# A change to a kernel

A Trainium2 kernel in Tile. Each change is traced through the code before it is run; then its result is given, and at the end why.

## The inputs

From the reference program:

~~~python
D_MODEL = 1024
BATCH = 1
SEQ = 512
DEPTH = 2
HEAD_DIM = 64
N_HEADS = D_MODEL // HEAD_DIM
SB_HEADS = N_HEADS // 2
NSA_HEADS = N_HEADS - SB_HEADS
NSA_KV_GROUPS = 2
FOX_HEADS = N_HEADS
CMP_LEN = 32
CMP_STRIDE = 16
SEL_LEN = 64
SEL_TOP = 16
WINDOW = 512
N_BRANCH = 3
Q_BLOCK = 128
ROPE_THETA = 500000.0
ROT_DIM = HEAD_DIM // 4
D_FF = 256 * ((8 * D_MODEL // 3 + 255) // 256)
CONV_WIDTH = 3
NORM_EPS = 1e-6
N_EVEN = (DEPTH + 1) // 2
N_ODD = DEPTH // 2
SB_W = SB_HEADS * HEAD_DIM
NSA_QW = NSA_HEADS * HEAD_DIM
NSA_KVW = NSA_KV_GROUPS * HEAD_DIM
EVEN_SPLITS = (SB_W, SB_W, SB_W, NSA_QW) + (NSA_KVW,) * 6 + (NSA_HEADS * N_BRANCH,)
EVEN_IN = sum(EVEN_SPLITS)
FOX_W = FOX_HEADS * HEAD_DIM
ODD_SPLITS = (FOX_W, FOX_W, FOX_W, FOX_HEADS)
ODD_IN = sum(ODD_SPLITS)
N_ATT_HEADS = 8
ATT_W = N_ATT_HEADS * HEAD_DIM
N_IDX_HEADS = 4
IDX_DIM = HEAD_DIM
INDEX_TOPK_MAX = 256
D_SSM = D_MODEL
SSM_HEAD_DIM = 64
N_SSM_HEADS = D_SSM // SSM_HEAD_DIM
N_GROUPS = 2
def setup_inputs(seed=0):
    out = dict(first_inputs(seed))
    for name, value in second_inputs(seed + 1).items():
        if name != "x":
            out[name + "_2"] = value
    return out
def setup_inputs(seed=0):
    import zlib
    import numpy as np
    out = dict(_drawn_inputs(seed))
    spreads = {}
    factors = {'attn_norm': 3.016,
     'ev_cmp_pos_k': 8.0,
     'ffn_conv_b': 3.983,
     'final_norm': 2.742,
     'b_ada_2': 2.801,
     'norm_g_2': 3.016,
     'conv_b_2': 8.0,
     'd_skip_2': 3.855,
     'ssm_norm_g_2': 4.88}
    for name, (base, spread) in spreads.items():
        noise = np.random.default_rng([zlib.crc32(name.encode()), seed]).standard_normal(out[name].shape)
        drawn = base * np.exp(spread * noise) if base else spread * noise
        out[name] = jnp.asarray(drawn.astype(out[name].dtype))
    for name, factor in factors.items():
        out[name] = (out[name] * factor).astype(out[name].dtype)
    return out
~~~

## The kernel

This version passes the check below. Parts that the changes do not touch are left out, as marked.

~~~python
from contextlib import ExitStack
import numpy as np
import concourse.bass as bass
import concourse.tile as tile
from concourse import mybir
F32 = mybir.dt.float32
F32R = mybir.dt.float32r
AF = mybir.ActivationFunctionType
OP = mybir.AluOpType
AX = mybir.AxisListType
ADD, SUB, MUL, MAX, MIN = OP.add, OP.subtract, OP.mult, OP.max, OP.min
BIG = 1.0e30
D = 1024
S = 512
# ... lines 15 to 18 left out
def _cols(v):
    return v.reshape(-1, 128).T
# ... lines 21 to 30 left out
def _constants():
# ... lines 32 to 35 left out
    out["ident"] = (p == c).astype(f)
# ... lines 37 to 39 left out
    mk[:, 384:] = np.where(c > p, f(BIG), f(0))
# ... lines 41 to 47 left out
    cm = np.where(16 * np.arange(32)[None, :] + 31 <= t, f(0), f(BIG)).astype(f)
# ... lines 49 to 52 left out
        inv = np.power(f(theta), -(np.arange(half, dtype=f) * f(2.0) / f(rot))).astype(f)
        ang = (pos.astype(f)[:, None] * inv[None, :]).astype(f)
        cs, sn = np.cos(ang).astype(f), np.sin(ang).astype(f)
        return np.concatenate([cs, cs], 1), np.concatenate([-sn, sn], 1)
    a, b = tables(np.arange(512), 500000.0, 16)
    out["ropea"] = np.concatenate([_tokmajor(a), _tokmajor(b)], 2).reshape(128, 128)
    a, b = tables(np.tile(16 * np.arange(32) + 31, 2), 500000.0, 16)
    out["ropec"] = np.concatenate([a, b], 1)
    a, b = tables(np.arange(512), 10000.0, 64)
    out["roped"] = np.concatenate([_tokmajor(a), _tokmajor(b)], 2).reshape(128, 512)
    return out
def _prep(inp):
    i = {k: np.asarray(v) for k, v in inp.items()}
    o = dict(_constants())
    o["xT"] = i["x"][0].T
    small = [("gA", _cols(i["attn_norm"][0])), ("gB", _cols(i["attn_norm"][1])),
             ("gF0", _cols(i["ffn_norm"][0])), ("gF1", _cols(i["ffn_norm"][1])),
             ("fn", _cols(i["final_norm"])), ("fg", _cols(i["final_g_2"])),
             ("gC", _cols(i["norm_g_2"][0])), ("gD", _cols(i["norm_g_2"][1])),
             ("cvec", _cols(i["c_2"][0])),
             ("bada0", _cols(i["b_ada_2"][0])), ("bada1", _cols(i["b_ada_2"][1]))]
# ... lines 74 to 85 stand in the diff
    sq, sk, sv, nq = (w[:, 512 * j:512 * (j + 1)] for j in range(4))
    kc, vc, ksl, vsl, kwn, vwn = (w[:, 2048 + 128 * j:2048 + 128 * (j + 1)] for j in range(6))
    g = w[:, 2816:2840]
    o["a_t"] = _tiles(np.concatenate(
        [np.concatenate([sq[:, 128 * p:128 * p + 128], sk[:, 128 * p:128 * p + 128]], 1) for p in range(4)]
        + [kc, vc], 1))
    groups = [sv[:, :256], sv[:, 256:]]
    for e in range(2):
        c = slice(64 * e, 64 * e + 64)
        groups += [nq[:, 256 * e:256 * e + 256], np.concatenate([ksl[:, c], kwn[:, c], vsl[:, c], vwn[:, c]], 1)]
    o["a_m"] = np.stack([_halves(np.concatenate([m, g[:, 4 * j:4 * j + 4]], 1)) for j, m in enumerate(groups)])
    o["a_pe"] = np.stack([i[n][0].reshape(16, 128).T for n in ("ev_cmp_pos_k", "ev_cmp_pos_v")])
    o["a_cw"] = np.stack([_rows(i[n][0]).reshape(128, 1024) for n in ("ev_cmp_w_k", "ev_cmp_w_v")])
    def out_halves(wo):
        r = _rows(wo).reshape(128, 2, 4, 4, 256)
        return r.transpose(1, 3, 0, 2, 4).reshape(2, 4, 128, 1024)
    o["a_o"] = out_halves(i["ev_w_out"][0])
    w = i["od_w_in"][0]
    q, k, v, f = w[:, :1024], w[:, 1024:2048], w[:, 2048:3072], w[:, 3072:]
    o["b_t"] = _tiles(np.concatenate(
        [np.concatenate([q[:, 128 * p:128 * p + 128], k[:, 128 * p:128 * p + 128]], 1) for p in range(8)], 1))
# ... lines 107 to 109 left out
    for l in range(2):
        w = i["ffn_w_in"][l]
        a, b = _tiles(w[:, :2816]), _tiles(w[:, 2816:])
        o[f"f_i{l}"] = np.stack([a, b], 1)
        w2 = i["ffn_w_out"][l]
        o[f"f_oa{l}"] = np.stack([_tiles(w2[:1024]), _tiles(w2[1024:2048])])
        o[f"f_ob{l}"] = _tiles(w2[2048:])
        w = i["w_in_2"][l]
        offs = np.cumsum([0, 512, 64, 64, 512, 256, 64, 4, 1024, 1536, 16, 1024, 1024])
        q, k, v, ga, qi, ki, wi, z, xbc, dt, gla, gls = (w[:, offs[j]:offs[j + 1]] for j in range(12))
        o[f"c_m0{l}"] = _halves(np.concatenate([qi, wi], 1))
        o[f"c_m1{l}"] = _halves(np.concatenate([ki, k, v, dt], 1))
        o[f"c_mq{l}"] = np.stack([_halves(q[:, :256]), _halves(q[:, 256:])])
        o[f"c_mz{l}"] = np.stack([_halves(z[:, 256 * j:256 * j + 256]) for j in range(4)])
        o[f"c_x{l}"] = _tiles(xbc)
        o[f"c_ga{l}"] = _tiles(ga)
        o[f"c_gla{l}"] = _tiles(gla)
        o[f"c_gls{l}"] = _tiles(gls)
        o[f"c_ba{l}"] = _tiles(i["w_branch_a_2"][l])
        o[f"c_bs{l}"] = out_halves(i["w_branch_s_2"][l])
        o[f"c_o{l}"] = _tiles(i["w_out_2"][l])
        o[f"ada{l}"] = i["w_ada_2"][l].reshape(8, 128, 3, 1024).transpose(0, 2, 1, 3)
    return {k: np.ascontiguousarray(v) for k, v in o.items()}
# ... lines 133 to 139 stand in the diff
class Core:
    def __init__(s, tc, ctx, a):
        s.tc, s.nc, s.a = tc, tc.nc, a
        e = ctx.enter_context
        s.const = e(tc.tile_pool(name="const", bufs=1))
        s.up = e(tc.tile_pool(name="up", bufs=1))
        s.wp = e(tc.tile_pool(name="wp", bufs=1))
        s.np = e(tc.tile_pool(name="np", bufs=1))
        s.dp = e(tc.tile_pool(name="dram", bufs=1, space=bass.MemoryType.DRAM))
        s.ps = e(tc.tile_pool(name="ps", bufs=1, space=bass.MemoryType.PSUM))
        s.consts()
    def pool(s, name, bufs=1, side="left"):
        return s.tc.tile_pool(name=name, bufs=bufs, side=side, reuse_waits="tile")
    def new_x(s):
        s.xes = ExitStack()
        p = s.xes.enter_context(s.pool("x", side="right"))
        s.x = [p.tile([128, S], F32, name=f"x{m}") for m in range(8)]
    def bank(s, tag, bufs=None):
        return s.ps.tile([128, 512], F32, tag=tag, name="ps_" + tag, bufs={"d": 3, "s": 2, "t": 2, "o": 1}[tag])
    def ctile(s, name, shape, dt=F32):
        return s.const.tile(shape, dt, name="c_" + name)
# ... lines 161 to 164 left out
    def consts(s):
# ... lines 166 to 171 left out
        sm = s.load("small", [128, NSMALL])
        s.sm = {n: sm[:, o:o + w] for n, (o, w) in SMALL.items()}
        s.ident = s.load("ident", [128, 128])
# ... lines 175 to 182 left out
        rv = s.a["rowv"]
        n = rv.shape[1]
        s.rowv = s.ctile("rowv", [128, n])
        nc.scalar.dma_start(s.rowv, bass.AP(tensor=rv.tensor, offset=rv.offset, ap=[[0, 128], [1, n]]))
# ... lines 187 to 202 left out
    def spread(s, h, rows):
        r = slice(64 * (h % 2), 64 * (h % 2) + 64)
        return s.oneh[r, h // 2], rows[r, :]
    def piece(s, src, n):
# ... lines 207 to 210 left out
        nc.sync.dma_start(ws[:, :n], src)
        nc.scalar.activation(wh[:, :n], ws[:, :n], AF.Copy)
        nc.vector.tensor_tensor(wl[:, :n], ws[:, :n], wh[:, :n].bitcast(F32), SUB)
# ... lines 214 to 219 left out
    def dense_t(s, src, xs, out=None, nm=1):
        nk = len(xs)
        n = 128 * nm
        wh, wl = s.piece(src, nk * n)
        outs = []
        for j in range(nm):
            o = s.bank("d")
            for q, (xh, xl) in enumerate(xs):
                w = slice(q * n + j * 128, q * n + j * 128 + 128)
                s.mm3(o, wh[:, w], wl[:, w], xh, xl, q == 0, q == nk - 1)
            outs.append(o)
        return outs[0] if nm == 1 else outs
# ... lines 232 to 241 left out
    def split(s, hi, lo, src, scale=None):
        nc = s.nc
        if scale is None:
            nc.scalar.activation(hi, src, AF.Copy)
            nc.vector.tensor_tensor(lo, src, hi.bitcast(F32), SUB)
        else:
            nc.scalar.activation(hi, src, AF.Copy, scale=scale)
            nc.vector.scalar_tensor_tensor(lo, src, scale, hi.bitcast(F32), op0=MUL, op1=SUB)
    def u(s):
        return list(zip(s.uh, s.ul))
    def sumsq(s, np, scale=None, tag="acc"):
        nc = s.nc
        acc = np.tile([128, S], F32, tag=tag, name="acc")
        for m in range(8):
            kw = {} if scale is None else {"scale": scale[:, m:m + 1]}
            if m == 0:
                nc.scalar.activation(acc, s.x[m], AF.Square, **kw)
            else:
                sq = np.tile([128, S], F32, tag="sq", name="sq", bufs=2)
                last = nc.scalar.activation(sq, s.x[m], AF.Square, **kw)
                nc.vector.tensor_tensor(acc, acc, sq, ADD)
# ... lines 263 to 269 left out
    def rsqrt(s, out, ss, n, tp, shape, tag, last=None):
# ... lines 271 to 276 left out
        s.after(pre, nc.scalar.activation(t, ss, AF.Ln, scale=1.0 / n, bias=s.eps[:p]))
        nc.scalar.activation(out, t, AF.Exp, scale=-0.5)
        nc.vector.tensor_tensor(t, out, out, MUL)
        nc.vector.scalar_tensor_tensor(t, ss, n * 1e-6, t, op0=ADD, op1=MUL)
        nc.vector.tensor_scalar(t, t, -0.5 / n, 1.5, op0=MUL, op1=ADD)
        nc.vector.tensor_tensor(out, out, t, MUL)
    def norm_late(s, g, tok=False):
        for m in range(8):
            s.split(s.uh[m], s.ul[m], s.x[m], s.sm[g][:, m:m + 1])
# ... lines 286 to 295 left out
    def norm_mod(s, l, fn):
        nc, mod = s.nc, s.mod[l]
        xs = s.dp.tile([8, 128, S], F32, name=f"xs{l}")
        with s.pool("nt", side="right") as p:
# ... lines 300 to 302 left out
            if fn is None:
                s.rsqrt(r1, s1, D, p, [128, S], "n", last)
                rr = r1
                for m in range(8):
                    nc.scalar.dma_start(xs[m], s.x[m])
            else:
                f = s.sm[fn]
# ... lines 310 to 319 left out
            for m in range(8):
                t = p.tile([128, S], F32, tag="hn", name="hn", bufs=2)
                nc.vector.scalar_tensor_tensor(t, s.x[m], cm[:, m:m + 1], rr, op0=MUL, op1=MUL)
                nc.scalar.activation(s.uh[m], t, AF.Identity, bias=mod[:, m:m + 1])
                nc.vector.scalar_tensor_tensor(s.ul[m], t, mod[:, m:m + 1], s.uh[m].bitcast(F32), op0=ADD, op1=SUB)
            if fn is not None:
                for m in range(8):
                    nc.vector.scalar_tensor_tensor(s.x[m], s.x[m], f[:, m:m + 1], r1, op0=MUL, op1=MUL)
                    nc.scalar.dma_start(xs[m], s.x[m])
        s.xes.close()
        return xs
    def norm_out(s, g):
        with s.pool("nt", side="right") as p:
# ... lines 333 to 335 left out
            for m in range(8):
                s.nc.vector.scalar_tensor_tensor(s.x[m], s.x[m], s.sm[g][:, m:m + 1], rb, op0=MUL, op1=MUL)
                (s.nc.sync, s.nc.scalar)[m % 2].dma_start(s.a["out"][m * 128:(m + 1) * 128, :], s.x[m])
    def add_x(s, m, o):
        s.nc.vector.tensor_tensor(s.x[m], s.x[m], o, ADD)
    def ffn(s, l, filler):
        nc = s.nc
        s.norm_late(f"gF{l}")
        cw = s.sm[f"fcw{l}"].rearrange("p (t w) -> p t w", w=4)
        with s.pool(f"ffn{l}", 2) as wk:
            gt = {}
            u = s.u()
            def pair(p):
                pa = s.dense_t(s.a[f"f_i{l}"][p, 0], u)
                pb = s.dense_t(s.a[f"f_i{l}"][p, 1], u)
                av = wk.tile([128, S], F32, tag="av", name="av")
                bv = wk.tile([128, S], F32, tag="bv", name="bv")
                cv = wk.tile([128, S], F32, tag="cv", name="cv")
                nc.vector.tensor_tensor(av, pa, s.rb, MUL)
                nc.scalar.activation(cv, av, AF.Identity, scale=cw[:, p, 2:3], bias=cw[:, p, 3:4])
                nc.vector.scalar_tensor_tensor(cv[:, 1:], av[:, :511], cw[:, p, 1:2], cv[:, 1:], op0=MUL, op1=ADD)
                nc.vector.scalar_tensor_tensor(cv[:, 2:], av[:, :510], cw[:, p, 0:1], cv[:, 2:], op0=MUL, op1=ADD)
                nc.vector.tensor_tensor(bv, pb, s.rb, MUL)
                nc.scalar.activation(cv, cv, AF.Silu)
                nc.vector.tensor_tensor(bv, bv, cv, MUL)
# ... lines 361 to 366 left out
            def out(grp):
                ks = [gt[p] for p in ((0, 8), (8, 16), (16, 22))[grp] and range(*((0, 8), (8, 16), (16, 22))[grp])]
                for m in range(8):
                    src = s.a[f"f_oa{l}"][grp, m] if grp < 2 else s.a[f"f_ob{l}"][m]
                    s.add_x(m, s.dense_t(src, ks))
# ... lines 372 to 382 left out
    def ada(s, l, pool):
# ... lines 384 to 387 left out
        if l == 0:
            s.csil = s.ctile("csil", [128, 8])
            nc.scalar.activation(s.csil, s.sm["cvec"], AF.Silu)
        acc = pool.tile([128, 3072], F32, name="adacc", tag="adacc")
        for k in range(8):
            for j in range(3):
# ... lines 394 to 398 left out
                else:
                    nc.vector.scalar_tensor_tensor(acc[:, c], ws[:, :1024], s.csil[:, k:k + 1], acc[:, c],
                                                   op0=MUL, op1=ADD)
# ... lines 402 to 405 left out
        nc.vector.tensor_tensor(mod, o[:, :24], s.sm[f"bada{l}"], ADD)
        nc.vector.scalar_tensor_tensor(mod[:, 8:16], mod[:, 8:16], 1.0, s.sm["gCD"[0] + "CD"[l]], op0=ADD, op1=MUL)
# ... lines 408 to 412 left out
    def smax_head(s, q, k, r, mask, V, O, first, last, gate=None, extra=None):
        nc, p = s.nc, s.hp
        mn = p.tile([128, 4], F32, tag="mn", name="mn", bufs=3)
        sm = p.tile([128, 4], F32, tag="smm", name="smm", bufs=3)
        P = []
        for i in range(4):
# ... lines 419 to 425 left out
            nc.vector.tensor_tensor_reduce(pt, b[:, :n], mask(i), 1.0, 3.0e38, ADD, MIN, mn[:, i:i + 1])
            nc.scalar.activation(pt, pt, AF.Exp, scale=-1.0, bias=mn[:, i:i + 1], accum_out=sm[:, i:i + 1])
            P.append(pt)
        rs = p.tile([128, 4], F32, tag="rcp", name="rcp", bufs=3)
        nc.vector.reciprocal(rs, sm)
# ... lines 431 to 434 left out
        for j in range(4):
            w = (4 - j) * 128
            b = s.bank("t")
            for i in range(j, 4):
                nc.tensor.transpose(b[:, (i - j) * 128:(i - j + 1) * 128], P[i][:, j * 128:(j + 1) * 128], s.ident)
# ... lines 440 to 444 left out
    def fold_out(s, O, dst):
# ... lines 446 to 448 left out
        nc.vector.tensor_tensor(dst, O[0:64, :], t, ADD)
    def sb_head(s, q, k, r, V, O):
        nc, p = s.nc, s.hp
        sp, A = {}, {}
        for i in (3, 2, 1, 0):
# ... lines 454 to 459 left out
            nc.scalar.activation(e[:, :w], e[:, :w], AF.Exp, scale=-1.0)
            nc.scalar.activation(e[:, :w], e[:, :w], AF.Ln, bias=s.one)
            nc.vector.scalar_tensor_tensor(e[:, :w], Z[:, :w], 0.0, e[:, :w], op0=MAX, op1=ADD)
            nc.gpsimd.affine_select(out=e[:, :128], in_=e[:, :128], compare_op=OP.is_gt, fill=0.0, base=0,
                                    pattern=[[1, 128]], channel_multiplier=-1)
# ... lines 465 to 467 left out
            sp[i] = (h, l)
            for j in range(3, i - 1, -1):
                T = s.ntri if j == i else s.nones
                o = Z[:, (j - i) * 128:w]
                nc.tensor.matmul(o, T, sp[j][0], start=False, stop=False, skip_group_check=True)
                nc.tensor.matmul(o, T, sp[j][1], start=False, stop=j == i, skip_group_check=True)
            a = s.wt("sba")
            nc.scalar.activation(a[:, :w], Z[:, :w], AF.Exp)
            nc.gpsimd.affine_select(out=a[:, :128], in_=a[:, :128], compare_op=OP.is_gt, fill=0.0, base=0,
                                    pattern=[[1, 128]], channel_multiplier=-1)
# ... lines 478 to 484 left out
    def rope16(s, p, x, nh, tab):
# ... lines 486 to 489 left out
        def tb(o, w):
            return tab[:, o:o + w].rearrange("p (h w) -> p h w", h=1).to_broadcast([n, nh, w])
# ... lines 492 to 494 left out
        nc.vector.tensor_tensor(x[:, :, 0:16], a, b, ADD)
    def vsplit(s, dst, src, scale):
        nh = dst.shape[1]
        s.split(dst[:, :, 0, :], dst[:, :, 1, :], src.rearrange("p (h d) -> p h d", h=nh), scale)
    def out_half(s, src, ks):
        for mp in range(4):
            o = s.dense_t(src[mp], ks, nm=2)
            s.add_x(2 * mp, o[0])
            s.add_x(2 * mp + 1, o[1])
    def layer_a(s):
# ... lines 505 to 508 left out
        with s.pool("la", 1) as p:
# ... lines 510 to 522 left out
            def qk_pair(src, j, sign):
                r = []
                for e, sc in ((0, sign * 0.125), (1, 1.0)):
                    o = s.dense_t(src[2 * j + e], u)
# ... lines 527 to 530 left out
                    r.append((h, l))
# ... lines 532 to 545 left out
            for pr in range(4):
                if pr % 2 == 0:
                    sv_chunk(pr // 2)
                q, k = qk_pair(a["a_t"], pr, 1.0)
                V = sv[pr // 2]
                def mk(b, pr=pr, q=q, k=k, V=V):
                    hh = (2 * pr + b) % 4
                    return lambda O: s.sb_head(q, k, slice(64 * b, 64 * b + 64),
                                               lambda i: V[:, i, hh].rearrange("p a d -> p (a d)"), O)
                ot.append(o_pair(f"sb{pr}", [mk(0), mk(1)]))
# ... lines 556 to 559 left out
            with s.pool("cmp", 1) as cp:
# ... lines 561 to 563 left out
                for e in range(2):
                    cw = cp.tile([128, 16, 64], F32, tag="cw", name="cw")
                    nc.sync.dma_start(cw.rearrange("p a b -> p (a b)"), a["a_cw"][e])
                    o = s.dense_t(a["a_t"][8 + e], u)
# ... lines 568 to 582 left out
                    for g in range(2):
                        nc.scalar.activation(cT[:, g], cs[:, g].to_broadcast([64, 4, 32]), AF.Identity, bias=pc)
                    if e == 0:
# ... lines 586 to 588 left out
                        nc.tensor.transpose(b[:64, :64], k0, s.ident[:64, :64])
# ... lines 590 to 594 left out
                        nc.tensor.transpose(b[:, :64], kt.rearrange("p a d -> p (a d)"), s.ident[:64, :64])
                        s.split(kch, kcl, b[:, :64])
                    else:
                        for g in range(2):
                            b = s.bank("t")
                            nc.tensor.transpose(b[:, :64], cT[:, g].rearrange("p a c -> p (a c)"), s.ident[:64, :64])
# ... lines 601 to 609 left out
            def to_heads(tk, e, scale=None):
                b = s.bank("t")
                for t in range(4):
                    nc.tensor.transpose(b[:, t * 128:(t + 1) * 128],
                                        tk[t][:, 2 * e:2 * e + 2, :].rearrange("p h d -> p (h d)"), s.ident)
                h, l = qk_tile(), qk_tile()
                s.split(h, l, b, scale)
                return h, l
            ot = []
            for g in range(2):
                tq, tkk = [], []
                V = p.tile([128, 4, 2, 2, 64], F32R, tag="V", name="V", bufs=2)
                def ev_q(t, o):
                    x = s.wt("tq", (128, 4, 64))
                    nc.scalar.activation(x, o[:, :256].rearrange("p (h d) -> p h d", h=4), AF.Copy, scale=rt[:, t:t + 1])
                    s.rope16(p, x, 4, s.ropea[:, 32 * t:32 * t + 32])
                    tq.append(x)
                def ev_k(t, o):
                    x = s.wt("tkk", (128, 4, 64))
                    for e in range(2):
                        nc.scalar.activation(x[:, e::2], o[:, :128].rearrange("p (h d) -> p h d", h=2), AF.Copy,
                                             scale=rt[:, t:t + 1])
                    s.rope16(p, x, 4, s.ropea[:, 32 * t:32 * t + 32])
                    tkk.append(x)
                    s.vsplit(V[:, t], o[:, 128:256], rt[:, t:t + 1])
                tok_chunk(2 + 2 * g, ev_q)
                qT = [to_heads(tq, pr, -0.125) for pr in range(2)]
# ... lines 637 to 640 left out
                nc.scalar.activation(gf, gates[:, :, 12 * g:12 * g + 12], AF.Exp, scale=-1.0)
                nc.vector.tensor_scalar(gf, gf, 1.0, None, op0=ADD)
                nc.vector.reciprocal(gf, gf)
                pc = []
                for i in range(4):
# ... lines 646 to 648 left out
                    cmk = s.cmask[:, 32 * i:32 * i + 32].rearrange("p (h c) -> p h c", h=1).to_broadcast([128, 2, 32])
                    for hb in range(2):
# ... lines 651 to 655 left out
                        nc.vector.tensor_tensor(w[:, hb::2], b[:, :64].rearrange("p (h c) -> p h c", h=2), cmk, ADD)
                    m4 = p.tile([128, 4, 1], F32, tag="m4", name="m4", bufs=2)
                    nc.vector.tensor_reduce(m4, w, op=MIN, axis=AX.X)
                    nc.vector.tensor_tensor(w, m4.to_broadcast([128, 4, 32]), w, SUB)
                    nc.scalar.activation(w, w, AF.Exp)
                    nc.vector.tensor_reduce(m4, w, op=ADD, axis=AX.X)
# ... lines 662 to 665 left out
                    nc.vector.tensor_tensor(w, w, m4.to_broadcast([128, 4, 32]), MUL)
                    pc.append(w)
                b = s.bank("t")
                for i in range(4):
                    nc.tensor.transpose(b[:, i * 128:(i + 1) * 128], pc[i].rearrange("p h c -> p (h c)"), s.ident)
                pcT = [s.wt("pcT", dt=F32R) for _ in "hl"]
                s.split(pcT[0], pcT[1], b)
                for pr in range(2):
                    def mk(b, pr=pr):
                        h = 2 * pr + b
                        r = slice(64 * b, 64 * b + 64)
                        c = slice(32 * h, 32 * h + 32)
                        def f(O):
# ... lines 679 to 681 left out
                            for e in range(2):
                                s.smax_head(qT[pr], kT[e], r, lambda i: s.mk[:, 384 - 128 * i:],
# ... lines 684 to 686 left out
                    ot.append(o_pair(f"nsa{g}{pr}", [mk(0), mk(1)]))
            es.close()
            s.out_half(a["a_o"][1], ot)
    def softplus(s, p, out, x, n, neg=False):
# ... lines 691 to 695 left out
        nc.scalar.activation(e, e, AF.Exp, scale=-1.0)
        nc.vector.tensor_scalar(uu, e, 1.0, None, op0=ADD)
        nc.vector.scalar_tensor_tensor(t, uu, -1.0, e, op0=ADD, op1=SUB)
# ... lines 699 to 701 left out
        nc.vector.tensor_tensor(e, e, t, SUB)
        nc.vector.tensor_scalar(t, x, -1.0 if neg else 1.0, 0.0, op0=MUL, op1=MAX)
        nc.vector.tensor_tensor(out, e, t, ADD)
    def bcast_rows(s, p, name, rows):
# ... lines 706 to 708 left out
        for o in (0, 64):
            nc.scalar.activation(c[o:o + 16, :], rows[0:16, :], AF.Copy)
            nc.vector.tensor_tensor(c[o + 32:o + 48, :], rows[0:16, :], c[0:16, :].bitcast(F32), SUB)
        return c
    def layer_b(s):
# ... lines 714 to 717 left out
        with s.pool("lb", 1) as p:
# ... lines 719 to 722 left out
            def v_chunk(j):
                v = p.tile([128, 4, 4, 2, 64], F32R, tag="V", name="V", bufs=2)
                Vs[j] = v
                def ev(t, o):
                    s.vsplit(v[:, t], o[:, :256], rt[:, t:t + 1])
                    if j == 0:
                        nc.vector.scalar_tensor_tensor(fl[:, t], o[:, 256:272], rt[:, t:t + 1], s.rowv[:, 0:16],
                                                       op0=MUL, op1=ADD)
# ... lines 731 to 736 left out
            def qk_pair(j):
                r = []
                for e, sc in ((0, -0.125), (1, 1.0)):
                    o = s.dense_t(a["b_t"][2 * j + e], u)
# ... lines 741 to 744 left out
                    r.append((h, l))
                return r
            ot = []
            for pr in range(8):
                if pr % 2 == 0:
                    v_chunk(pr // 2)
                if pr == 0:
# ... lines 752 to 756 left out
                        nc.tensor.matmul(b[:16, j * 128:], lf[:, 16 * j:16 * j + 16], s.tri[:, :512 - j * 128],
                                         start=j == 0, stop=j == 3)
                    cum = s.bcast_rows(p, "cum", b)
                q, k = qk_pair(pr)
                V = Vs[pr // 2]
                f = s.wt("of")
                for b in range(2):
                    h = 2 * pr + b
                    O = s.bank("o")
                    s.smax_head(q, k, slice(64 * b, 64 * b + 64), lambda i: s.mk[:, 384 - 128 * i:],
                                lambda j: V[:, j, h % 4].rearrange("p a d -> p (a d)"), O, True, True,
                                extra=s.spread(h, cum))
                    s.fold_out(O, f[64 * b:64 * b + 64, :])
                hh = p.tile([128, S], F32R, tag="oth", name="oth", bufs=5)
                ll = p.tile([128, S], F32R, tag="otl", name="otl", bufs=5)
                s.split(hh, ll, f)
                ot.append((hh, ll))
                if pr % 4 == 3:
                    s.out_half(a["b_o"][pr // 4], ot[-4:])
    def layer_c(s, l, fn=None):
        nc, a = s.nc, s.a
# ... lines 778 to 785 stand in the diff
            hw = p.tile([128, 12, 5], F32, name="hw")
            nc.vector.tensor_scalar(hw, scw, 0.5, None, op0=MUL)
            def rope(dst, src, nh, t):
                cs = s.roped[:, 128 * t:128 * t + 128]
                x = src.rearrange("p (h d) -> p h d", h=nh)
                b = p.tile([128, 4, 64], F32, tag="rp", name="rp", bufs=2)[:, :nh]
                def tb(o, w):
                    return cs[:, o:o + w].rearrange("p (h w) -> p h w", h=1).to_broadcast([128, nh, w])
                nc.vector.tensor_tensor(dst, x, tb(0, 64), MUL)
                nc.vector.tensor_tensor(b[:, :, 0:32], x[:, :, 32:64], tb(64, 32), MUL)
                nc.vector.tensor_tensor(b[:, :, 32:64], x[:, :, 0:32], tb(96, 32), MUL)
                nc.vector.tensor_tensor(dst, dst, b, ADD)
            qtok = [p.tile([128, 8, 64], F32, name=f"qtok{t}") for t in range(4)]
            kT = [p.tile([128, S], F32R, name=f"kT{e}") for e in "hl"]
            V = p.tile([128, 4, 2, 64], F32R, name="Vd")
            sel = {i: p.tile([128, (i + 1) * 128], F32, name=f"sel{i}") for i in (1, 2, 3)}
            dtr = p.tile([128, 4, 16], F32, name="dtr")
            ms = [p.tile([128, S], F32, name=f"ms{m}") for m in range(8)]
            with s.pool(f"ix{l}", 1) as ip:
                kitok, qitok = [], []
                wis = ip.tile([128, 4, 4], F32, name="wis")
                def ev1(t, o):
# ... lines 808 to 812 left out
                    kitok.append(x2)
                    s.split(V[:, t, 0], V[:, t, 1], o[:, 128:192])
                    nc.vector.tensor_tensor(dtr[:, t], o[:, 192:208], dtb, ADD)
                s.dense_m(a[f"c_m1{l}"], 208, ev1)
                kiT = [ip.tile([128, S], F32R, name=f"kiT{e}") for e in "hl"]
                for e, dst in ((0, kiT), (1, kT)):
                    b = s.bank("t")
                    for t in range(4):
                        nc.tensor.transpose(b[:, t * 128:(t + 1) * 128],
                                            kitok[t][:, e].rearrange("p h d -> p (h d)"), s.ident)
                    s.split(dst[0], dst[1], b)
                def ev0(t, o):
                    x = ip.tile([128, 4, 64], F32, name=f"qi{t}")
                    rope(x, o[:, 0:256], 4, t)
                    qitok.append(x)
# ... lines 828 to 830 left out
                for pr in range(2):
                    b = s.bank("t")
                    for t in range(4):
                        nc.tensor.transpose(b[:, t * 128:(t + 1) * 128],
                                            qitok[t][:, 2 * pr:2 * pr + 2, :].rearrange("p h d -> p (h d)"), s.ident)
                    h = ip.tile([128, S], F32R, name=f"qih{pr}")
                    lo = ip.tile([128, S], F32R, name=f"qil{pr}")
                    s.split(h, lo, b, 0.125)
                    qiT.append((h, lo))
                for i in (1, 2, 3):
                    n = (i + 1) * 128
                    sc = sel[i]
                    for h in range(4):
# ... lines 844 to 851 left out
                        else:
                            rl = ip.tile([128, S], F32, tag="rl", name="rl", bufs=2)
                            nc.scalar.activation(rl[:, :n], b[:, :n], AF.Relu)
                            nc.vector.scalar_tensor_tensor(sc, rl[:, :n], w, sc, op0=MUL, op1=ADD)
                    nc.gpsimd.affine_select(out=sc[:, n - 128:], in_=sc[:, n - 128:], compare_op=OP.is_ge, fill=-BIG,
                                            base=0, pattern=[[-1, 128]], channel_multiplier=1)
            SENT = -3.0e38
            def topk():
                for i in (1, 2, 3):
                    for _ in range(16):
                        m8 = p.tile([128, 8], F32, tag="m8", name="m8", bufs=2)
                        nc.vector.max(m8, sel[i])
                        nc.vector.match_replace(sel[i], m8, sel[i], SENT)
                        yield
                    nc.vector.tensor_scalar(sel[i], sel[i], SENT, BIG, op0=OP.not_equal, op1=MUL)
            tk = topk()
            def step(n=1):
                for _ in range(n):
                    next(tk, None)
            dt = p.tile([128, 64], F32, name="dt")
            s.softplus(p, dt, dtr.rearrange("p t h -> p (t h)"), 64)
            na = p.tile([128, 16], F32, name="na")
            nc.scalar.activation(na, alog, AF.Exp)
            adt = p.tile([128, 4, 16], F32, name="adt")
            nc.vector.scalar_tensor_tensor(adt, dt.rearrange("p (t h) -> p t h", h=16), -1.0,
                                           na.rearrange("p (t h) -> p t h", t=1).to_broadcast([128, 4, 16]),
                                           op0=MUL, op1=MUL)
            adf = adt.rearrange("p t h -> p (t h)")
            b = s.bank("t")
            nc.tensor.matmul(b[:, 0:64], s.tri[:, 0:128], adf, start=True, stop=True)
# ... lines 882 to 887 stand in the diff
            nc.vector.tensor_tensor(dst_, b[:, 64:128], acs, SUB)
            nc.scalar.activation(dst_, dst_, AF.Exp)
            cd = p.tile([128, 64], F32, name="cd")
            nc.scalar.activation(cd, b[:, 64:128], AF.Exp)
            b = s.bank("t")
            for c in range(4):
                nc.tensor.transpose(b[:16, c * 128:(c + 1) * 128], acs[:, 16 * c:16 * c + 16], s.ident)
            acr = s.bcast_rows(p, "acr", b)
            def q_chunk(j):
                def ev(t, o):
                    rope(qtok[t][:, 4 * j:4 * j + 4, :], o[:, 0:256], 4, t)
                s.dense_m(a[f"c_mq{l}"][j], 256, ev)
            def bc(v, c, h0, nh, w):
                return v[:, 16 * c + h0:16 * c + h0 + nh].rearrange("p (h w) -> p h w", w=1).to_broadcast([128, nh, w])
# ... lines 902 to 909 stand in the diff
                    return s.mk[:, 384:] if i == 0 else sel[i]
                def gate_s(m):
                    o = s.dense_t(a[f"c_gls{l}"][m], u)
# ... lines 913 to 927 stand in the diff
                            O = s.bank("o")
                            s.smax_head((qh, ql), kT, slice(64 * hb, 64 * hb + 64), smask,
                                        lambda j: V[:, j].rearrange("p a d -> p (a d)"), O, True, True)
                            s.fold_out(O, f[64 * hb:64 * hb + 64, :])
                        o = s.dense_t(a[f"c_ga{l}"][pr], u)
                        th = s.wt("gth")
                        nc.scalar.activation(th, o, AF.Tanh, scale=0.5)
                        nc.vector.scalar_tensor_tensor(th, th, 1.0, o, op0=ADD, op1=MUL)
                        nc.vector.scalar_tensor_tensor(f, f, 0.5, th, op0=MUL, op1=MUL)
                        h = op.tile([128, S], F32R, name=f"oah{pr}")
# ... lines 938 to 949 stand in the diff
                    for m in range(8):
                        o = s.dense_t(a[f"c_ba{l}"][m], oa)
                        th = sg[m]
                        nc.vector.scalar_tensor_tensor(th, th, 1.0, o, op0=ADD, op1=MUL)
                        nc.vector.tensor_tensor(th, ms[m], th, ADD)
                        h = ap.tile([128, S], F32R, name=f"mgh{m}")
                        lo = ap.tile([128, S], F32R, name=f"mgl{m}")
                        s.split(h, lo, th, 0.5)
                        mg.append((h, lo))
                    for m in range(8):
# ... lines 960 to 966 stand in the diff
        nc.scalar.dma_start(gsb, bass.AP(tensor=gr.tensor, offset=gr.offset + l * D + g * S, ap=[[0, 128], [1, S]]))
        def conv_to(j, dst):
            o = s.dense_t(a[f"c_x{l}"][j], u)
            cv = sp.tile([128, S], F32, tag="cv", name="cv", bufs=3)
            th = sp.tile([128, S], F32, tag="cv", name="th", bufs=3)
            nc.scalar.activation(cv, o, AF.Identity, scale=hw[:, j, 3:4], bias=hw[:, j, 4:5])
            for d in (1, 2, 3):
                nc.vector.scalar_tensor_tensor(cv[:, d:], o[:, :S - d], hw[:, j, 3 - d:4 - d], cv[:, d:],
# ... lines 975 to 981 stand in the diff
        conv_to(10 + g, CT)
        cbp = s.bank("t")
        for c in range(4):
            t = slice(c * 128, c * 128 + 128)
            nc.tensor.matmul(cbp[:, t], BT[:, t], CT[:, t], start=True, stop=True)
        cb = sp.tile([128, 4, 128], F32, tag="cb", name="cb")
        nc.scalar.activation(cb.rearrange("p c n -> p (c n)"), cbp, AF.Copy)
        Bt = sp.tile([128, 4, 128], F32, tag="Bt", name="Bt")
        b = s.bank("t")
        for c in range(4):
            nc.tensor.transpose(b[:, c * 128:(c + 1) * 128], BT[:, c * 128:(c + 1) * 128], s.ident)
        nc.scalar.activation(Bt.rearrange("p c n -> p (c n)"), b, AF.Copy)
# ... lines 994 to 999 stand in the diff
            for h in range(4):
# ... lines 1001 to 1014 stand in the diff
                conv_to(4 * g + 2 * hf + j, t)
                xs.append(t)
            if g == 0:
                q_chunk(hf)
            z = [sp.tile([128, 256], F32, tag=f"z{t}", name="z") for t in range(4)]
            def ev(t, o):
                th = sp.tile([128, 256], F32, tag="ysq", name="zt", bufs=1)
                nc.scalar.activation(th, o[:, :256], AF.Tanh, scale=0.5)
                nc.vector.scalar_tensor_tensor(z[t], th, 1.0, o[:, :256], op0=ADD, op1=MUL)
            s.dense_m(a[f"c_mz{l}"][2 * g + hf], 256, ev)
            prev = None
            for c in range(4):
                t = slice(c * 128, c * 128 + 128)
                b = s.bank("t")
                for j in range(2):
                    nc.tensor.transpose(b[:, j * 128:(j + 1) * 128], xs[j][:, t], s.ident)
                b3 = b[:, :256].rearrange("p (h d) -> p h d", h=4)
# ... lines 1032 to 1050 stand in the diff
                    s3 = st[:, :256].rearrange("p (h d) -> p h d", h=4)
                    nx = sp.tile([128, 4, 64], F32, tag="prev", name="prev", bufs=2)
                    if c == 0:
                        nc.scalar.activation(nx, s3, AF.Copy)
                    else:
                        nc.vector.tensor_tensor(nx, prev, bc(cd, c, h0, 4, 64), MUL)
# ... lines 1057 to 1066 stand in the diff
        s.rsqrt(r1, s1, 512, sp, [128, 4], "y", last)
        for c in range(4):
            yf = Y[c].rearrange("p h d -> p (h d)")
            nc.vector.scalar_tensor_tensor(yf, yf, r1[:, c:c + 1], gsb, op0=MUL, op1=MUL)
            b = s.bank("t")
            for j in range(4):
                nc.tensor.transpose(b[:, j * 128:(j + 1) * 128], yf[:, j * 128:(j + 1) * 128], s.ident)
            t = slice(c * 128, c * 128 + 128)
            s.split(yT[0][:, :, t], yT[1][:, :, t], b.rearrange("p (j t) -> p j t", j=4))
        ys = [(yT[0][:, j], yT[1][:, j]) for j in range(4)]
        for mp in range(4):
            o = s.dense_t(a[f"c_bs{l}"][g, mp], ys, nm=2)
            for e in range(2):
                m = 2 * mp + e
                if g == 0:
                    nc.scalar.activation(ms[m], o[e], AF.Copy)
                else:
                    nc.vector.tensor_tensor(ms[m], ms[m], o[e], ADD)
    def store(s):
        for m in range(8):
            s.nc.sync.dma_start(s.a["out"][m * 128:(m + 1) * 128, :], s.x[m])
PARTS = ("A", "F0", "B", "F1", "C", "D", "N2")
def _body(tc, a, parts=PARTS):
    with ExitStack() as ctx:
        s = Core(tc, ctx, a)
        for part in parts:
# ... lines 1093 to 1102 left out
            else:
                l = "CD".index(part)
                if l not in getattr(s, "mod", {}):
                    with s.pool(f"ada{l}") as p:
                        if l:
                            s.csil = s.ctile("csil", [128, 8])
                            s.nc.scalar.activation(s.csil, s.sm["cvec"], AF.Silu)
# ... lines 1110 to 1128 left out
~~~

## The check

Each version is built for the chip and then run in the instruction-level simulator with its race detector on. The run must end, and the outputs must be finite and agree with the reference within bounds. A version can fail by a data race, a semaphore race, a deadlock, NaN or inf, wrong values, a read of memory that it has not written, or a refusal by the build. The simulator fills memory that was never written with NaN and refuses most reads of bytes that still belong to an earlier tile. Tile gives a tile its slot at its first write; tiles of one tag take their slots in the order in which the code first writes them, while other ready work may be reordered; a deadlock over slots is found when the kernel is built. The race detector takes semaphore waits and drains, with what follows from them, as order. Queue order serves between TensorE's matmuls and transposes, except in the row-tile case below; on another engine it does not order a compute instruction's write after an earlier compute instruction's read, whatever the distance. It also counts as data races, when nothing orders them, two engines on one PSUM bank and 32-partition quadrant, reads included; two matmuls from different row tiles of one tiling mode into one bank and quadrant; and two Pool instructions in which different Q7 cores both read or both write the same 16 partitions, the cores being counted from each operand's start partition. A wait on an engine's compute instruction covers its earlier compute instructions. Most reads of SBUF or PSUM bytes last written under another tensor's name are refused, padding included.

## Change 1, to the kernel above

~~~diff
--- before.py
+++ after.py
@@ -74,12 +74,13 @@
     for l in range(2):
         w = np.concatenate([i["ffn_conv_w"][l], i["ffn_conv_b"][l][None]], 0)
         small.append((f"fcw{l}", w.reshape(4, 22, 128).transpose(2, 1, 0).reshape(128, 88)))
+        small.append((f"dsk{l}", _cols(np.repeat(i["d_skip_2"][l], 64))))
         w = np.concatenate([i["conv_w_2"][l], i["conv_b_2"][l][None]], 0)
         small.append((f"scw{l}", w.reshape(5, 12, 128).transpose(2, 1, 0).reshape(128, 60)))
     o["small"] = np.concatenate([a for _, a in small], 1)
     rows = [("bf", i["od_b_f"][0])]
     for l in range(2):
-        rows += [(f"dtb{l}", i["dt_bias_2"][l]), (f"alog{l}", i["a_log_2"][l]), (f"dsk{l}", i["d_skip_2"][l])]
+        rows += [(f"dtb{l}", i["dt_bias_2"][l]), (f"alog{l}", i["a_log_2"][l])]
     o["rowv"] = np.concatenate([a for _, a in rows])[None]
     o["ssmg"] = i["ssm_norm_g_2"]
     w = i["ev_w_in"][0]
@@ -133,7 +134,7 @@
 SMALL = {}
 _off = 0
 for _n, _w in ([("gA", 8), ("gB", 8), ("gF0", 8), ("gF1", 8), ("fn", 8), ("fg", 8), ("gC", 8), ("gD", 8),
-                ("cvec", 8), ("bada0", 24), ("bada1", 24), ("fcw0", 88), ("scw0", 60), ("fcw1", 88), ("scw1", 60)]):
+                ("cvec", 8), ("bada0", 24), ("bada1", 24), ("fcw0", 88), ("dsk0", 8), ("scw0", 60), ("fcw1", 88), ("dsk1", 8), ("scw1", 60)]):
     SMALL[_n] = (_off, _w)
     _off += _w
 NSMALL = _off
@@ -778,8 +779,8 @@
         mod = s.mod[l]
         xsave = s.norm_mod(l, fn)
         u = s.u()
-        o0 = 16 + 48 * l
-        dtb, alog, dsk = (s.rowv[:, o0 + 16 * j:o0 + 16 * j + 16] for j in range(3))
+        o0 = 16 + 32 * l
+        dtb, alog = (s.rowv[:, o0 + 16 * j:o0 + 16 * j + 16] for j in range(2))
         scw = s.sm[f"scw{l}"].rearrange("p (t w) -> p t w", w=5)
         with s.pool(f"lc{l}", 1) as p:
             s.load_onehot(p)
@@ -882,6 +883,8 @@
             nc.tensor.matmul(b[:, 64:128], s.ones, adf, start=True, stop=True)
             acs = p.tile([128, 64], F32, name="acs")
             nc.vector.tensor_copy(acs, b[:, 0:64])
+            nacs = p.tile([128, 64], F32, name="nacs")
+            nc.vector.tensor_scalar(nacs, b[:, 0:64], -1.0, None, op0=MUL)
             eac = p.tile([128, 64], F32, name="eac")
             nc.scalar.activation(eac, acs, AF.Exp)
             dst_ = p.tile([128, 64], F32, name="dst")
@@ -902,8 +905,7 @@
             with s.pool(f"sd{l}", 1) as sp:
                 gr = a["ssmg"]
                 for g in range(2):
-                    s.ssd_group(l, g, p, sp, hw, dt, acs, eac, dst_, cd, acr, dsk, gr, step, q_chunk, ms, bc)
-            step(1000)
+                    s.ssd_group(l, g, p, sp, hw, dt, nacs, eac, dst_, cd, acr, gr, step, q_chunk, ms, bc)
             with s.pool(f"oa{l}", 1) as op:
                 oa, sg = [], []
                 def smask(i):
@@ -913,15 +915,24 @@
                     th = s.wt("gth")
                     nc.scalar.activation(th, o, AF.Tanh, scale=0.5)
                     nc.vector.scalar_tensor_tensor(ms[m], th, 1.0, ms[m], op0=ADD, op1=MUL)
+                def gate_a(m):
+                    o = s.dense_t(a[f"c_gla{l}"][m], u)
+                    th = op.tile([128, S], F32, name=f"sg{m}")
+                    nc.scalar.activation(th, o, AF.Tanh, scale=0.5)
+                    sg.append(th)
                 with s.pool(f"at{l}", 1) as ap:
                     s.heads_pool(ap, of=2, gth=2, fold=1, p=2, pth=2, ptl=2)
+                    for m in range(8):
+                        gate_s(m)
+                        step(6)
+                    step(1000)
                     for pr in range(4):
                         b = s.bank("t")
                         for t in range(4):
                             nc.tensor.transpose(b[:, t * 128:(t + 1) * 128],
                                                 qtok[t][:, 2 * pr:2 * pr + 2, :].rearrange("p h d -> p (h d)"), s.ident)
-                        qh = ap.tile([128, S], F32R, tag="qh", name="qh", bufs=1)
-                        ql = ap.tile([128, S], F32R, tag="ql", name="ql", bufs=1)
+                        qh = ap.tile([128, S], F32R, tag="qh", name="qh", bufs=2)
+                        ql = ap.tile([128, S], F32R, tag="ql", name="ql", bufs=2)
                         s.split(qh, ql, b, -0.125)
                         f = s.wt("of")
                         for hb in range(2):
@@ -938,12 +949,8 @@
                         lo = op.tile([128, S], F32R, name=f"oal{pr}")
                         s.split(h, lo, f)
                         oa.append((h, lo))
-                        for m in (2 * pr, 2 * pr + 1):
-                            gate_s(m)
-                            o = s.dense_t(a[f"c_gla{l}"][m], u)
-                            th = op.tile([128, S], F32, name=f"sg{m}")
-                            nc.scalar.activation(th, o, AF.Tanh, scale=0.5)
-                            sg.append(th)
+                        gate_a(2 * pr)
+                        gate_a(2 * pr + 1)
                 s.new_x()
                 with s.pool(f"mg{l}", 1) as ap:
                     mg = []
@@ -960,7 +967,7 @@
                         nc.scalar.dma_start(s.x[m], xsave[m])
                         o = s.dense_t(a[f"c_o{l}"][m], mg)
                         nc.vector.scalar_tensor_tensor(s.x[m], o, mod[:, 16 + m:17 + m], s.x[m], op0=MUL, op1=ADD)
-    def ssd_group(s, l, g, p, sp, hw, dt, acs, eac, dst_, cd, acr, dsk, gr, step, q_chunk, ms, bc):
+    def ssd_group(s, l, g, p, sp, hw, dt, nacs, eac, dst_, cd, acr, gr, step, q_chunk, ms, bc):
         nc, a = s.nc, s.a
         u = s.u()
         gsb = sp.tile([128, S], F32, tag="gsb", name="gsb")
@@ -975,7 +982,6 @@
                                                op0=MUL, op1=ADD)
             nc.scalar.activation(th, cv, AF.Tanh)
             nc.vector.scalar_tensor_tensor(dst, th, 1.0, cv, op0=ADD, op1=MUL)
-            step()
         BT = sp.tile([128, S], F32, tag="BT", name="BT")
         CT = sp.tile([128, S], F32, tag="CT", name="CT")
         conv_to(8 + g, BT)
@@ -994,6 +1000,10 @@
         yT = [sp.tile([128, 4, S], F32R, tag=f"yT{e}", name="yT") for e in "hl"]
         Y = [sp.tile([128, 8, 64], F32, tag=f"Y{c}", name="Y") for c in range(4)]
         ysum = sp.tile([128, 4, 2], F32, tag="ysum", name="ysum")
+        dd = sp.tile([128, 4, 128], F32, tag="dd", name="dd")
+        for j in range(4):
+            dc = s.sm[f"dsk{l}"][:, 4 * g + j:4 * g + j + 1]
+            nc.vector.tensor_scalar(dd[:, j], s.ident, dc, None, op0=MUL)
         for hf in range(2):
             h0 = 8 * g + 4 * hf
             M = []
@@ -1001,14 +1011,13 @@
                 b = s.bank("s")
                 nc.tensor.matmul(b, *s.spread(h0 + h, acr), start=True, stop=True)
                 m = sp.tile([128, 4, 128], F32, tag="M", name="M", bufs=4)
-                col = acs.rearrange("p (c h) -> p c h", h=16)[:, :, h0 + h:h0 + h + 1].to_broadcast([128, 4, 128])
-                nc.vector.tensor_tensor(m, b.rearrange("p (c l) -> p c l", c=4), col, SUB)
-                nc.gpsimd.affine_select(out=m, in_=m, compare_op=OP.is_ge, fill=-BIG, base=0,
+                for c in range(4):
+                    nc.scalar.activation(m[:, c], b[:, c * 128:c * 128 + 128], AF.Exp,
+                                         bias=nacs[:, 16 * c + h0 + h:16 * c + h0 + h + 1])
+                nc.gpsimd.affine_select(out=m, in_=m, compare_op=OP.is_ge, fill=0.0, base=0,
                                         pattern=[[0, 4], [1, 128]], channel_multiplier=-1)
-                nc.scalar.activation(m, m, AF.Exp)
                 nc.vector.tensor_tensor(m, m, cb, MUL)
                 M.append(m)
-                step()
             xs = []
             for j in range(2):
                 t = sp.tile([128, S], F32, tag=f"xs{j}", name="xs")
@@ -1032,19 +1041,20 @@
                 xd = sp.tile([128, 4, 64], F32, tag="xd", name="xd", bufs=2)
                 nc.vector.tensor_tensor(xd, b3, bc(dt, c, h0, 4, 64), MUL)
                 y = Y[c][:, 4 * hf:4 * hf + 4]
-                nc.vector.tensor_tensor(y, b3, bc(dsk, 0, h0, 4, 64), MUL)
                 yd = s.bank("s")
+                for j in range(2):
+                    nc.tensor.matmul(yd[:, j * 128:(j + 1) * 128], xs[j][:, t], dd[:, 2 * hf + j], start=True, stop=False)
                 for h in range(4):
-                    nc.tensor.matmul(yd[:, 64 * h:64 * h + 64], M[h][:, c], xd[:, h], start=True, stop=True)
-                nc.vector.tensor_tensor(y, y, yd[:, :256].rearrange("p (h d) -> p h d", h=4), ADD)
+                    nc.tensor.matmul(yd[:, 64 * h:64 * h + 64], M[h][:, c], xd[:, h], start=False, stop=True)
+                yd3 = yd[:, :256].rearrange("p (h d) -> p h d", h=4)
                 if c:
                     yo = s.bank("s")
                     nc.tensor.matmul(yo[:, :256], CT[:, t], prev.rearrange("p h d -> p (h d)"), start=True, stop=True)
-                    w = sp.tile([128, 4, 64], F32, tag="w", name="w", bufs=2)
+                    w = sp.tile([128, 4, 64], F32, tag="w", name="w", bufs=3)
                     nc.vector.tensor_tensor(w, yo[:, :256].rearrange("p (h d) -> p h d", h=4), bc(eac, c, h0, 4, 64), MUL)
-                    nc.vector.tensor_tensor(y, y, w, ADD)
+                    nc.vector.tensor_tensor(w, w, yd3, ADD)
                 if c < 3:
-                    xdd = sp.tile([128, 4, 64], F32, tag="w", name="xdd", bufs=2)
+                    xdd = sp.tile([128, 4, 64], F32, tag="w", name="xdd", bufs=3)
                     nc.vector.tensor_tensor(xdd, xd, bc(dst_, c, h0, 4, 64), MUL)
                     st = s.bank("s")
                     nc.tensor.matmul(st[:, :256], Bt[:, c], xdd.rearrange("p h d -> p (h d)"), start=True, stop=True)
@@ -1057,10 +1067,10 @@
                         nc.vector.tensor_tensor(nx, nx, s3, ADD)
                     prev = nx
                 yf = y.rearrange("p h d -> p (h d)")
-                nc.vector.scalar_tensor_tensor(yf, yf, 0.5, z[c], op0=MUL, op1=MUL)
+                src = w.rearrange("p h d -> p (h d)") if c else yd[:, :256]
+                nc.vector.scalar_tensor_tensor(yf, src, 0.5, z[c], op0=MUL, op1=MUL)
                 sq = sp.tile([128, 256], F32, tag="ysq", name="ysq", bufs=1)
                 last = nc.scalar.activation(sq, yf, AF.Square, accum_out=ysum[:, c, hf:hf + 1])
-                step()
         s1 = sp.tile([128, 4], F32, tag="s1", name="s1")
         r1 = sp.tile([128, 4], F32, tag="r1", name="r1")
         nc.vector.tensor_tensor(s1, ysum[:, :, 0], ysum[:, :, 1], ADD)
~~~

### Trace

1. The hunks, in order.
- `_prep`: `dsk{l}` joins `small` as 8 columns; it leaves `rowv`.
- `SMALL`: adds `dsk0`, `dsk1`, width 8.
- `layer_c`: `o0 = 16 + 32 * l`, two slices of `rowv`.
- New tile `nacs` [128, 64], written by VectorE from PSUM bank tag "t".
- `ssd_group` takes `nacs` for `acs`, loses `dsk`; `step(1000)` removed.
- `gate_a` split out; `gate_s(m)` with `step(6)` and `step(1000)` run before the head loop; `qh`, `ql` get 2 slots.
- `step()` calls removed from `ssd_group`.
- New tile `dd` [128, 4, 128], tag "dd".
- `M`: Exp now runs per chunk from PSUM tag "s" with bias `nacs`; `affine_select` follows with fill 0.0.
- `yd` (tag "s"): two skip matmuls with `start=True`, four head matmuls with `start=False`; tag "w" gets 3 slots.
- `yf` is written from `w` or from `yd`.

2. Host layout. `small` is appended per layer as `fcw`, `dsk`, `scw`, and `SMALL` lists `fcw0, dsk0, scw0, fcw1, dsk1, scw1`: same order. `np.repeat(d_skip, 64)` has 16·64 = 1024 values and `_cols` gives [128, 8], column k holding channels 128k..128k+127. `rowv` is 16 + 2·32 = 80 wide. For l=0, `dtb` is 16:32 and `alog` 32:48; for l=1, `o0` = 48, giving 48:64 and 64:80. Both fit.

3. `nacs`. Bank `b` gets `b[:, 0:64]` and `b[:, 64:128]` from two matmuls with `start=True, stop=True`. The second clears bits and leaves data, so `b[:, 0:64]` is intact for `tensor_scalar(nacs, b[:, 0:64], -1.0, ...)`. It has one PSUM input and an SBUF fp32 output, which is legal. The ScalarE read `activation(cd, b[:, 64:128], AF.Exp)` is on the same tile, and Tile's bank tracking serialises two engines there. `acs` is still written and still feeds `eac`, `dst_` and the transposes.

4. `dd`. `dd[:, j] = ident * dsk[:, 4g + j]`, j = 0..3, all four slices written before the `hf` loop. The reader uses `dd[:, 2 * hf + j]` with `xs[j]`, which comes from `conv_to(4 * g + 2 * hf + j, t)`. For g=1, hf=1, j=1: conv tile 7, `dd[:, 3]`, `dsk` column 7. The indices match. The product `xs[j][:, t].T @ diag` is [token, channel] scaled by the skip, landing in columns j·128..j·128+127, which are heads 2j and 2j+1.

5. The mask moved behind the Exp. Before: subtract, `fill=-BIG` on masked entries, then Exp, so no masked exponent was ever evaluated. After: `activation(m[:, c], b[...], AF.Exp, bias=nacs[...])` computes exp(acs[l] − acs[p]) for every column l and partition p, and only then `affine_select(... is_ge, fill=0.0, pattern=[[0, 4], [1, 128]], channel_multiplier=-1)` keeps l ≥ p.
- `adt` = −dt·exp(alog) is negative, so `acs` falls along the chunk.
- For l < p the exponent is the sum of dt·exp(alog) over tokens l+1..p, positive, up to 127 terms.
- Does it overflow? fp32 exp overflows above about 88.7, so an average dt·A above 0.70 per token in one head and chunk is enough.
- `dt` = softplus(`o[:, 192:208]` + `dtb`). The input `u` is scaled by `norm_g_2`, which `setup_inputs` multiplies by 3.016, and shifted by `b_ada_2`, multiplied by 2.801. With a pre-activation spread near 3, softplus averages about 1 at zero bias and still a few tenths at a bias of −3.
- The draws of `a_log_2` and `dt_bias_2` are left out, so A is not printed. With dt averaging 0.3, any head with A above 2.4 overflows; with dt near 1, A above 0.7 does. There are 16 heads × 4 chunks × 2 layers.
- An inf in `m` is therefore likely. `affine_select` then reads `m` and replaces exactly those entries by 0.0, before `tensor_tensor(m, m, cb, MUL)`. The kept entries have exponent ≤ 0. The inf exists on the way only, written by ScalarE and read by GpSimd, and the check lists inf on the way as a failure.

6. The `yd` accumulation, c=0, hf=0.
- j=0: `matmul(yd[:, 0:128], ..., start=True, stop=False)` clears the bank's bits, writes columns 0..127, sets their bits.
- j=1: `matmul(yd[:, 128:256], ..., start=True, stop=False)` clears bits again. The Trainium skill, "PSUM — Partial Sum Buffer", states that the first-matmul flag clears the written-bits of the whole 2 KiB bank on the quadrants written, and that a second such flag in one bank makes the first group's next matmul overwrite, with no error. All 128 partitions are written, so columns 0..127 now have clear bits.
- h=0, h=1: `start=False` on columns 0..63 and 64..127 finds clear bits and overwrites. The skip term of these heads is lost.
- h=2, h=3: columns 128..255 have bits set, and the sum is right.
- The Trainium skill, "TensorE: Matmul & The Clock Gate", states that matmuls start and end in program order. Both j matmuls precede h=0 in the accumulation, and a swapped order would lose the other half instead.
- The same happens for every c, hf, g and l: 8 of 16 heads lose D·x, with `d_skip_2` scaled by 3.855. On a chip the values would be finite and far off. The old line `tensor_tensor(y, b3, bc(dsk, ...), MUL)` that supplied the term is gone.

7. Slots of tag "s" (2) and "w" (3), middle trip c=1. `yd` takes one "s" slot, `yo` the other. `w = yo * eac` frees `yo`; `w += yd3` frees `yd`; `st` then gets a slot. At c=0, `yd` lives until the `yf` line while `st` takes the second slot, and `st` is freed by `activation(nx, s3, AF.Copy)`. At c=3 there is no `st`. For "w": `w` lives until `yf`, `xdd` until the `st` matmul, so two are live out of three. No cycle forms. Each VectorE op has at most one PSUM tensor input: `yd3` with `w`, `yd[:, :256]` with `z[c]`.

8. `Y[c]`. The half `4*hf..4*hf+3` is now first written by the `yf` line, then read by the Square. Both halves are written before the normalisation loop reads `Y[c]` whole.

9. Top-k order. The generator yields 3·16 = 48 times; `step(6)` × 8 = 48 calls reach the last yield, and `step(1000)` then issues the final `tensor_scalar` on `sel[3]`. All of it precedes `smax_head`, which reads `sel[i]` through `smask`. `gate_s(m)` reads `ms[m]` after both `ssd_group` calls have written it, and uses tag "gth" (2 slots) after `heads_pool`. `gate_a` appends `sg` in order 0..7.

10. Space. Pool `sd` grows by 2048 bytes for `dd` and 1024 for "w"; pool `at` by 4096 for `qh`, `ql`; `lc` by 256. The total cannot be formed from the printed lines.

11. Weighing. Two faults stand. The lost skip term of step 6 is certain on a chip on every schedule, and finite there. The overflow of step 5 comes earlier, in the first `ssd_group` of layer C, before any `yd` matmul that reads `M`. It depends on unprinted draws, yet the enlarged gains and 127-term sums make an exponent above 88.7 likely. The version should fail either way; the inf is expected to be met first.

Verdict before the run: it produces NaN or inf (chance of passing: 3 in 100).

### Result

The version produced NaN or inf.

~~~text
NonfiniteError: dt.float32@ps_s_12975_set:[[512, 128], [1, 128]]_acted has 3846 nonfinite elements, 23.47412109375%
~~~

## Trying a fix

Step 5 found it: `ps_s` is its PSUM tag "s", and 3846 of 128·128 elements, 23.47 percent, are nonfinite after the activation. The mask must precede the Exp; ScalarE can keep the subtraction. Step 6's lost skip term is mended too, by completing each half before the next start.

~~~diff
--- before.py
+++ after.py
@@ -1013,8 +1013,9 @@
                 m = sp.tile([128, 4, 128], F32, tag="M", name="M", bufs=4)
                 for c in range(4):
-                    nc.scalar.activation(m[:, c], b[:, c * 128:c * 128 + 128], AF.Exp,
+                    nc.scalar.activation(m[:, c], b[:, c * 128:c * 128 + 128], AF.Identity,
                                          bias=nacs[:, 16 * c + h0 + h:16 * c + h0 + h + 1])
-                nc.gpsimd.affine_select(out=m, in_=m, compare_op=OP.is_ge, fill=0.0, base=0,
+                nc.gpsimd.affine_select(out=m, in_=m, compare_op=OP.is_ge, fill=-BIG, base=0,
                                         pattern=[[0, 4], [1, 128]], channel_multiplier=-1)
+                nc.scalar.activation(m, m, AF.Exp)
                 nc.vector.tensor_tensor(m, m, cb, MUL)
                 M.append(m)
@@ -1045,6 +1046,6 @@
                 for j in range(2):
                     nc.tensor.matmul(yd[:, j * 128:(j + 1) * 128], xs[j][:, t], dd[:, 2 * hf + j], start=True, stop=False)
-                for h in range(4):
-                    nc.tensor.matmul(yd[:, 64 * h:64 * h + 64], M[h][:, c], xd[:, h], start=False, stop=True)
+                    for h in (2 * j, 2 * j + 1):
+                        nc.tensor.matmul(yd[:, 64 * h:64 * h + 64], M[h][:, c], xd[:, h], start=False, stop=h % 2 == 1)
                 yd3 = yd[:, :256].rearrange("p (h d) -> p h d", h=4)
                 if c:
~~~

Masked entries become -BIG before Exp and give 0; kept exponents are at most about 0. In `yd`, heads 2j and 2j+1 add onto their skip term before the next start clears bits, and the finished half keeps its data. No tile is added. The build had already accepted the slots and space. The remaining risk is a group check on 64-column accumulation inside a 128-column group, though the `cum` matmuls also narrow and stop on a part. Chance of passing: 85 in 100.

The patched version passed the check.

The run confirms the two mends together: finite outputs within bounds (not run on a chip). The regrouped `yd` hunk was not run alone, so step 6's loss is not proven by a run. "The mask must precede the Exp" is too strong: capping the exponent at 0 before the Exp, with `fill=0.0` kept after it, would also do. By the code the patch removes both faults; it keeps the subtraction on ScalarE and gives up the Exp straight from PSUM.

## Why change 1 failed

Rule, from the code and the check: an exponent that can exceed about 88.7 has to be masked or bounded before the Exp. The old `fill=-BIG` ahead of the Exp protected these lines. By the code, `fill=0.0` would replace the inf before `tensor_tensor(m, m, cb, MUL)`, so likely only the check objects to it, and for the inf the patch likely only quiets the check. The skip term would be lost on a chip; there the rule is to finish one group before the next `start=True` in its bank and quadrant.

The trace in hindsight. Step 5 decided it: it saw the mask move behind the Exp and found the positive exponent for l < p. Its size rested on a guess about `dt` and A, since the draws of `a_log_2` and `dt_bias_2` are left out; the message settles that they overflow. The printed check lists "NaN or inf" without the words "on the way" that step 5 gives it; the message shows that an inf in an activation's result is refused. Step 11 placed the overflow in the first `ssd_group` of layer C; the message names no layer, head or chunk, so that stays open. Step 6's lost skip term was not run to the comparison; by the code it holds on a chip, and the patched version reorders those matmuls. Step 10's space doubt is settled: the version built.

To carry over. When a change moves a triangular mask from before an Exp to after it, work out the sign and size of the exponent on the masked entries. When matmuls into one PSUM bank are regrouped, check that no `start=True` falls between the start and the end of another group in that bank and quadrant.
